# A change to a kernel

A Trainium2 kernel in Tile for eight cores. Each change is traced through the code before it is run; then its result is given, and at the end why.

## The inputs

From the reference program:

~~~python
D_MODEL = 1024
BATCH = 1
SEQ = 256
DEPTH = 2
GRID_W = 64
CTX_LEN = 256
HEAD_DIM = 128
FNET_GROUPS = 4
FNET_GROUP_DIM = 64
FNET_WIDTH = FNET_GROUPS * FNET_GROUP_DIM
GQA_Q_HEADS = 6
GQA_KV_HEADS = 2
GQA_GROUP = GQA_Q_HEADS // GQA_KV_HEADS
AB_IN_WIDTH = FNET_WIDTH + (GQA_Q_HEADS + 2 * GQA_KV_HEADS) * HEAD_DIM
AB_OUT_WIDTH = FNET_WIDTH + GQA_Q_HEADS * HEAD_DIM
ROPE_THETA = 10000.0
Q_BLOCK = 128
NA_HEADS = 8
NA_WIDTH = NA_HEADS * HEAD_DIM
NA_KH = 8
NA_KW = 16
NA_ROWS_PER_BLOCK = Q_BLOCK // GRID_W
NEG_INF = -1e30
N_EXPERTS = 64
TOP_K = 8
EXPERT_DIM = 256
SHARED_DIM = 256
ROUTE_SCALE = 2.5
MOE_BLOCK = 128
DN_ALPHA = (2 * DEPTH) ** 0.25
DN_BETA = (8 * DEPTH) ** -0.25
N_EVEN = (DEPTH + 1) // 2
N_ODD = DEPTH // 2
LN_EPS = 1e-6
RMS_EPS = 1e-6
kernel_name = "hybrid_fourier_gqa_natten_moe_deepnorm"
_drawn_inputs = setup_float32
def setup_float32(seed: int = 0) -> dict:
    key = jax.random.key(0)
    ks = iter(jax.random.split(key, 32))
    D = D_MODEL
    def nrm(shape, scale):
        return jax.random.normal(next(ks), shape, jnp.float32) * scale
    return {
        "x": nrm((BATCH, SEQ, D), 1.0),
        "c": nrm((BATCH, D), 1.0),
        "ctx": nrm((BATCH, CTX_LEN, D), 1.0),
        "c_ctx": nrm((D,), 1.0),
        "w_mod": nrm((DEPTH, D, 6 * D), 0.5 * D ** -0.5),
        "b_mod": nrm((DEPTH, 6 * D), 0.02),
        "ln1_g": 1.0 + nrm((DEPTH, D), 0.05),
        "ln1_b": nrm((DEPTH, D), 0.02),
        "ln2_g": 1.0 + nrm((DEPTH, D), 0.05),
        "ln2_b": nrm((DEPTH, D), 0.02),
        "ab_w_in": nrm((N_EVEN, D, AB_IN_WIDTH), D ** -0.5),
        "ab_w_fnet": nrm((N_EVEN, FNET_GROUPS, FNET_GROUP_DIM, FNET_GROUP_DIM), FNET_GROUP_DIM ** -0.5),
        "ab_q_norm": 1.0 + nrm((N_EVEN, HEAD_DIM), 0.05),
        "ab_k_norm": 1.0 + nrm((N_EVEN, HEAD_DIM), 0.05),
        "ab_w_out": nrm((N_EVEN, AB_OUT_WIDTH, D), AB_OUT_WIDTH ** -0.5 * DN_BETA),
        "na_w_in": nrm((N_ODD, D, 3 * NA_WIDTH), D ** -0.5),
        "na_rpb": nrm((N_ODD, NA_HEADS, 2 * NA_KH - 1, 2 * NA_KW - 1), 0.5),
        "na_w_out": nrm((N_ODD, NA_WIDTH, D), NA_WIDTH ** -0.5 * DN_BETA),
        "moe_w_router": nrm((DEPTH, D, N_EXPERTS), D ** -0.5),
        "moe_bias": nrm((DEPTH, N_EXPERTS), 0.01),
        "moe_w_gate": nrm((DEPTH, N_EXPERTS, D, EXPERT_DIM), D ** -0.5),
        "moe_w_up": nrm((DEPTH, N_EXPERTS, D, EXPERT_DIM), D ** -0.5),
        "moe_w_down": nrm((DEPTH, N_EXPERTS, EXPERT_DIM, D), EXPERT_DIM ** -0.5 * DN_BETA),
        "sh_w_gate": nrm((DEPTH, D, SHARED_DIM), D ** -0.5),
        "sh_w_up": nrm((DEPTH, D, SHARED_DIM), D ** -0.5),
        "sh_w_down": nrm((DEPTH, SHARED_DIM, D), SHARED_DIM ** -0.5 * DN_BETA),
    }
def setup_float32(seed=0):
    import zlib
    import numpy as np
    out = dict(_drawn_inputs(seed))
    spreads = {}
    factors = {'ctx': 3.64, 'ab_q_norm': 8.0, 'ab_k_norm': 8.0, 'na_rpb': 8.0}
    for name, (base, spread) in spreads.items():
        noise = np.random.default_rng([zlib.crc32(name.encode()), seed]).standard_normal(out[name].shape)
        drawn = base * np.exp(spread * noise) if base else spread * noise
        out[name] = __import__('jax').numpy.asarray(drawn.astype(out[name].dtype))
    for name, factor in factors.items():
        out[name] = (out[name] * factor).astype(out[name].dtype)
    return out
def setup_inputs():
    return {k: jnp.asarray(v).astype(jnp.bfloat16) for k, v in setup_float32(0).items()}
~~~

## The kernel

This version passes the check below. Parts that the changes do not touch are left out, as marked.

~~~python
import numpy as np
import ml_dtypes
import concourse.bass as bass
import concourse.tile as tile
from concourse import mybir
F32 = mybir.dt.float32
BF = mybir.dt.bfloat16
I32 = mybir.dt.int32
U32 = mybir.dt.uint32
AF = mybir.ActivationFunctionType
OP = mybir.AluOpType
AX = mybir.AxisListType
RG = [list(range(8))]
CHUNK = 128
ALL8 = ("core_a", "core_b", "hbm")
ALPHA = float((2 * 2) ** 0.25)
SCALE = float(128 ** -0.5)
BF_NP = ml_dtypes.bfloat16
def input_shard_spec():
    return {
        "w_mod": (None, None, ALL8),
        "b_mod": (None, ALL8),
        "moe_w_gate": (None, ALL8, None, None),
        "moe_w_up": (None, ALL8, None, None),
        "moe_w_down": (None, ALL8, None, None),
        "na_rpb": (None, ALL8, None, None),
    }
# ... lines 28 to 65 left out
    inc = ((col[None] >= st[:, None]) & (col[None] < st[:, None] + 16)).astype(np.float32)
# ... lines 67 to 85 left out
def kernel(tc, ins, outs):
# ... lines 87 to 90 left out
    with ExitStack() as st:
# ... lines 92 to 96 left out
        wk = phase.enter_context(tc.sbuf_pool(name="wkA", bufs=1))
        wk2 = phase.enter_context(tc.sbuf_pool(name="wkA2", bufs=2))
        psp = st.enter_context(tc.psum_pool(name="psp", bufs=8))
        def PS(name="ps"):
            return psp.tile([128, 512], F32, tag="ps", name=name)
        def PSB(name="psb"):
            return psp.tile([128, 1024], BF, tag="ps", name=name)
        def T(shape, dt, name, pool=con, **kw):
            return pool.tile(shape, dt, name=name, **kw)
        mult, add, sub = OP.mult, OP.add, OP.subtract
        V, S, G, P = nc.vector, nc.scalar, nc.gpsimd, nc.tensor
        pid = nc.sync.partition_id()
        pid = nc.sync.snap(pid)
        def after(dma, inst):
            tc.add_manual_dep(dma.ins, inst.ins.name,
                              mybir.DependencyInfo(mybir.DependencyClass.Sync, mybir.DependencyReason.DATA),
                              reason="load order")
        chain, gates, deep = [], [None], [2]
        def bulk(dst, src, gate=None):
            d = nc.sync.dma_start(dst, src)
            if gate is not None:
                gates[0] = gate
            if gates[0] is not None:
                after(d, gates[0])
            if len(chain) >= deep[0]:
                after(d, chain[-deep[0]])
            chain.append(d)
            return d
# ... lines 125 to 131 left out
        GUB, DNB = 8, 8
        def gutile(shape, name):
            return wpool.tile(shape, BF, tag="gu", name=name, bufs=GUB)
        wmod = [None, None]
        wmod[0] = [gutile([128, 8, 384], f"wmod0_{i}") for i in range(2)]
# ... lines 137 to 156 left out
        zero = T([128, 1024], BF, "zero")
# ... lines 158 to 161 left out
        hdram = [nc.dram_tensor(f"hrows{l}", [8, 64 // (l + 1), 1024], BF) for l in range(2)]
        ydram = [[nc.dram_tensor(f"yrows{l}_{i}", [512 // (l + 1) + 128, 1024], BF) for i in range(2)] for l in range(2)]
# ... lines 164 to 175 left out
        nc.sync.dma_start(win[2][:, 4:8], wsrc[:, 4:8, 1024:1536])
        def load_front(gate):
            nc.sync.dma_start(trig[:], tabs["trig"][bass.ds(pid * 128, 128), :].rearrange("p (c d) -> p c d", c=2))
            nc.sync.dma_start(perm[:], tabs["perm"][:, :])
            bulk(win[0][:], wsrc[:, :, 0:512], gate=gate)
            bulk(win[1][:], wsrc[:, :, 512:1024])
            nc.sync.dma_start(ft[:], tabs["ft"][bass.ds(pid * 64, 64), :].rearrange("p (c d) -> p c d", c=8))
            nc.sync.dma_start(bd[:], tabs["bd"][:, :].rearrange("p (c d) -> p c d", c=2))
            nc.sync.dma_start(wfn[:], ins["ab_w_fnet"][0].rearrange("(a g) c d -> (g c) a d", g=2))
        def load_attn(gate):
            deep[0] = 3
            zero_rows(0, 0, gate)
# ... lines 188 to 200 left out
            for qr in range(4):
                ap = bass.AP(rpb_t[:].tensor, (7 - qr) * 31 - 48, [[1, 64], [31, 4], [1, 64]])
                nc.sync.dma_start(raw[(qr % 2) * 64:(qr % 2) * 64 + 64, qr // 2, :, :], ap)
        def zero_rows(l, i, gate=None):
            for h in range(2 // (l + 1)):
                bulk(ydram[l][i][h * 256:(h + 1) * 256, :].rearrange("(a p) d -> p a d", p=128),
                     zero[:].unsqueeze(1).broadcast_to([128, 2, 1024]), gate=gate if h == 0 else None)
        def load_shared(l, gate=None):
            gu = gutile([128, 8, 2, 256], f"sgu{l}")
            bulk(gu[:, :, 0, :], ins["sh_w_gate"][l].rearrange("(k p) n -> p k n", p=128), gate=gate)
            bulk(gu[:, :, 1, :], ins["sh_w_up"][l].rearrange("(k p) n -> p k n", p=128))
            dn = wpool.tile([128, 2, 1024], BF, tag="dn", bufs=DNB, name=f"sdn{l}")
            bulk(dn[:], ins["sh_w_down"][l].rearrange("(k p) n -> p k n", p=128))
            shw.append((gu, dn))
        def load_gu(l, e, gate=None):
            gu = gutile([128, 8, 2, 256], f"gu{l}_{e}")
            bulk(gu[:, :, 0, :], ins["moe_w_gate"][l, e].rearrange("(k p) n -> p k n", p=128), gate=gate)
            bulk(gu[:, :, 1, :], ins["moe_w_up"][l, e].rearrange("(k p) n -> p k n", p=128))
            moe_w[l].append([gu, None])
        def load_dn(l, e):
            dn = wpool.tile([128, 2, 1024], BF, tag="dn", bufs=DNB, name=f"dn{l}_{e}")
            bulk(dn[:], ins["moe_w_down"][l, e].rearrange("(k p) n -> p k n", p=128))
            moe_w[l][e][1] = dn
# ... lines 224 to 241 left out
        def lnvec(i, l):
            o = 16 + 16 * i + 8 * l
            return vT[:, o:o + 8]
        xoT = T([128, 8, 64], F32, "xoT")
        def x_transpose():
            ps = PSB("xops")
            for k in range(8):
                P.transpose(ps[:, k * 64:(k + 1) * 64], xo[:, k * 128:(k + 1) * 128], ident[0:64, 0:64])
            V.tensor_copy(xoT[:], ps[:, 0:512].rearrange("p (k t) -> p k t", k=8))
        modall = []
        def mod_mine(l):
            ps = PS(f"modps{l}")
            pv = ps[:, 0:12].rearrange("p (m s) -> p m s", s=2)
            for m in range(6):
                for k in range(8):
                    P.matmul(pv[:, m, :], lhsT=wmod[l][m // 3][:, k, (m % 3) * 128:(m % 3 + 1) * 128], rhs=scT[:, k, :],
                             start=(k == 0), stop=(k == 7))
            if l == 0:
                vp2 = PSB("vps2")
                P.transpose(vp2[:, 0:96], vec[:], ident[0:96, 0:96])
                V.tensor_copy(vT[:], vp2[:, 0:96])
            mine = T([128, 6, 2], F32, f"modmine{l}")
            mi = V.tensor_tensor(mine[:], pv, vT[:, 80 + 6 * l:86 + 6 * l].unsqueeze(2).broadcast_to([128, 6, 2]), add)
            return mine, mi
        def mod_vecs(l, al):
            mv = T([128, 6, 8, 2], F32, f"mv{l}")
            V.tensor_copy(mv[:].rearrange("p v k s -> p (v k) s"), al[:].rearrange("p r m s -> p (r m) s"))
            V.tensor_scalar(mv[:, 1], mv[:, 1], 1.0, None, add)
            return mv
        def folded(l, mv, vi, i, li, name):
            G_ = T([128, 8, 2], F32, f"G{name}")
            B_ = T([128, 8, 2], F32, f"B{name}")
            V.tensor_tensor(G_[:], mv[:, vi + 1], lnvec(i, li).unsqueeze(2).broadcast_to([128, 8, 2]), mult)
            V.tensor_tensor(B_[:], mv[:, vi + 1], lnvec(i + 1, li).unsqueeze(2).broadcast_to([128, 8, 2]), mult)
            V.tensor_tensor(B_[:], B_[:], mv[:, vi], add)
            return G_, B_
# ... lines 278 to 280 left out
        with tc.collective(replica_groups=RG, shared_outs=[al0[:]], sems=1) as cc:
            (rv,) = cc.sems
            inc = cc.remote_dma_broadcast_einops(al0[:], mine0[:], remote_sem=rv, repeat="R p m s -> S p R m s")
            cc.wait_inc(rv, inc, acquire=[al0[:]])
        x_transpose()
        mv0 = mod_vecs(0, al0)
        def modulate(dst, srct, mv, n_s, w):
            for s in range(n_s):
                sl = slice(s * w, (s + 1) * w)
                tmp = wrk.tile([128, 8, w], F32, tag="modtmp", name="modtmp")
                V.tensor_tensor(tmp[:], srct[:, :, sl], mv[:, 1, :, s:s + 1].broadcast_to([128, 8, w]), mult)
                V.tensor_tensor(dst[:, :, sl], tmp[:], mv[:, 0, :, s:s + 1].broadcast_to([128, 8, w]), add)
# ... lines 293 to 296 left out
        def rsqrt_newton(dst, v, shape, its=2):
            yi = wrk.tile(shape, I32, tag=f"rsi{shape[1]}", name="rsi")
            t = wrk.tile(shape, F32, tag=f"rst{shape[1]}", name="rst")
            V.tensor_scalar(yi[:], v.bitcast(I32), 1, None, OP.logical_shift_right)
            V.tensor_scalar(yi[:], yi[:], -1.0, float(0x5F3759DF), mult, add)
            y = yi[:].bitcast(F32)
            for i in range(its):
                V.tensor_tensor(t[:], y, y, mult)
                V.scalar_tensor_tensor(t[:], t[:], -0.5, v, mult, mult)
                o = dst if i == its - 1 else y
                V.scalar_tensor_tensor(o, t[:], 1.5, y, add, mult)
        def project(ps, heads):
            for i, h in enumerate(heads):
                c0 = 256 + 128 * h
                j, o = c0 // 512, c0 % 512
                for k in range(8):
                    P.matmul(ps[:, i * 64:(i + 1) * 64], lhsT=win[j][:, k, o:o + 128], rhs=hoT[:, k, :],
                             start=(k == 0), stop=(k == 7))
        def rope(psv, nh, gain, name):
            g = T([128, 2, nh, 32], F32, f"{name}g", pool=wk)
            V.tensor_scalar(g[:].rearrange("p s h t -> p h s t"), psv.rearrange("p h (s t) -> p h s t", s=2),
                            gain, None, mult)
            rp = PS("rot")
            P.matmul(rp[:, 0:nh * 32], lhsT=perm[:], rhs=g[:, 0], start=True, stop=True)
            t1 = T([128, nh, 32], F32, f"{name}t1", pool=wk)
            V.tensor_tensor(t1[:], rp[:, 0:nh * 32].rearrange("p (h t) -> p h t", h=nh),
                            trig[:, 1:2, :].broadcast_to([128, nh, 32]), mult)
            V.tensor_tensor(g[:, 0], g[:, 0], trig[:, 0:1, :].broadcast_to([128, nh, 32]), mult)
            return g, t1
# ... lines 326 to 346 left out
        with tc.collective(replica_groups=RG, shared_outs=[kall[:]], sems=1) as cc:
            (rv,) = cc.sems
            inc = cc.remote_dma_broadcast_einops(kall[:], kown[:], remote_sem=rv, repeat="R p h t -> S p R h t")
            cc.wait_inc(rv, inc, acquire=[kall[:]])
        pvf = PS("pvf")
        for k in range(8):
# ... lines 353 to 359 left out
        with tc.collective(replica_groups=RG, shared_outs=[vfa[:]], sems=1) as cc:
            (rv,) = cc.sems
            inc = cc.remote_dma_broadcast_einops(vfa[:], vfo[:], remote_sem=rv, repeat="R p c -> S p R c")
            cc.wait_inc(rv, inc, acquire=[vfa[:]])
        pq = PS("pq")
        project(pq, range(6))
# ... lines 366 to 413 left out
        for cc_ in range(2):
# ... lines 415 to 418 left out
            A = wk2.tile([128, 128], BF, tag="fA", name="fA")
            S.copy(A[:], ps[:, 0:128])
            p2 = PS("fd")
            P.matmul(p2[:, 0:64], lhsT=mm[:, cc_, 0, :], rhs=A[:, 0:64], start=True, stop=False)
            P.matmul(p2[:, 0:64], lhsT=mm[:, cc_, 1, :], rhs=A[:, 64:128], start=False, stop=True)
            S.copy(oT[:, cc_, :], p2[:, 0:64])
        ptss = []
        def p_trans(i):
            pt = PSB("pt")
            for r in range(8):
                P.transpose(pt[0:64, r * 96:(r + 1) * 96], pbs[i][:, r, :], ident[0:96, 0:96])
            pts = wk2.tile([64, 8, 96], BF, tag="pts", name="pts")
            V.tensor_copy(pts[:], pt[0:64, 0:768].rearrange("p (a q) -> p a q", a=8))
            ptss.append(pts)
        p_trans(0)
        for i in range(4):
# ... lines 435 to 442 left out
        def softmax_rows(sview, np_, n, scale):
            mx = wk2.tile([128, 1], F32, tag="mx", name="mx")[0:np_]
            V.tensor_reduce(mx[:], sview, axis=AX.X, op=OP.max)
            nm = wk2.tile([128, 1], F32, tag="nm", name="nm")[0:np_]
            V.tensor_scalar(nm[:], mx[:], -scale, None, mult)
            sm = wk2.tile([128, 1], F32, tag="sm", name="sm")[0:np_]
            pe = wk2.tile([128, n], F32, tag=f"pe{n}", name="pe")[0:np_]
            S.activation(pe[:], sview, AF.Exp, bias=nm[:], scale=scale, accum_out=sm[:])
            V.reciprocal(sm[:], sm[:])
            pb_ = wk2.tile([128, n], BF, tag=f"pb{n}", name="pbf")[0:np_]
            V.tensor_scalar(pb_[:], pe[:], sm[:], None, mult)
            return pb_
        def proj_out(w, oT_, nt):
            ps = PS("yps")
            pv = ps[:, 0:8 * nt].rearrange("p (k t) -> p k t", k=8)
            for dk in range(8):
                for c_ in range(8):
                    P.matmul(pv[:, dk, :], lhsT=w[:, c_, dk * 128:(dk + 1) * 128], rhs=oT_[:, c_, :],
                             start=(c_ == 0), stop=(c_ == 7))
            return pv
        def layernorm(yv, xres, mv, gi, nt, ns):
            w = nt // ns
            z = wrk.tile([128, 8, nt], F32, tag=f"z{nt}", name="z", bufs=1)
            for s in range(ns):
                sl = slice(s * w, (s + 1) * w)
                V.tensor_tensor(z[:, :, sl], yv[:, :, sl], mv[:, gi, :, s:s + 1].broadcast_to([128, 8, w]), mult)
            V.scalar_tensor_tensor(z[:], xres[:], ALPHA, z[:], mult, add)
            zz = wrk.tile([128, 8, 2, nt], BF, tag=f"zz{nt}", name="zz", bufs=1)
            S.activation(zz[:, :, 1, :], z[:], AF.Square)
            V.tensor_copy(zz[:, :, 0, :], z[:])
            ps = PS("lnps")
            for k in range(8):
                P.matmul(ps[:, 0:2 * nt], lhsT=ones[:], rhs=zz[:, k, :, :], start=(k == 0), stop=(k == 7))
            mean = wrk.tile([128, nt], F32, tag=f"mean{nt}", name="mean", bufs=1)
            V.tensor_copy(mean[:], ps[:, 0:nt])
            var = wrk.tile([128, nt], F32, tag=f"var{nt}", name="var", bufs=1)
            V.tensor_tensor(var[:], mean[:], mean[:], mult)
            V.scalar_tensor_tensor(var[:], ps[:, nt:2 * nt], 1e-6, var[:], add, sub)
            V.tensor_scalar(var[:], var[:], 1e-6, None, OP.max)
            rstd = wrk.tile([128, nt], F32, tag=f"rstd{nt}", name="rstd", bufs=1)
            rsqrt_newton(rstd[:], var[:], [128, nt])
            xn = wrk.tile([128, 8, nt], F32, tag=f"xn{nt}", name="xn", bufs=1)
            V.tensor_tensor(xn[:], z[:], mean[:].unsqueeze(1).broadcast_to([128, 8, nt]), sub)
            V.tensor_tensor(xn[:], xn[:], rstd[:].unsqueeze(1).broadcast_to([128, 8, nt]), mult)
            return xn
        def affine(dst, xn, g, b, nt, ns, eng=None):
            eng = eng or V
            w = nt // ns
            for s in range(ns):
                sl = slice(s * w, (s + 1) * w)
                tmp = wrk.tile([128, 8, w], F32, tag=f"aff{w}", name="aff", bufs=1)
                eng.tensor_tensor(tmp[:], xn[:, :, sl], g(s).broadcast_to([128, 8, w]), mult)
                eng.tensor_tensor(dst[:, :, sl], tmp[:], b(s).broadcast_to([128, 8, w]), add)
        def gather_tok(src, nt, name):
            al = T([128, 8, 8, nt], BF, name, pool=wk, tag="tok8")
            with tc.collective(replica_groups=RG, shared_outs=[al[:]], sems=1) as cc:
                (rv,) = cc.sems
                inc = cc.remote_dma_broadcast_einops(al[:], src[:], remote_sem=rv, repeat="R p k t -> S p R k t")
                cc.wait_inc(rv, inc, acquire=[al[:]])
            return al
        def moe(l, h2f, nt, more=None, tail_loads=None, extra=None, done_hook=None, rs_hook=None):
            NT = 8 * nt
            NC = NT // 128
            h2 = T([128, 8, nt], BF, f"h2_{l}")
            V.tensor_copy(h2[:], h2f[:])
            lo = T([128, 8, nt], BF, f"h2lo{l}", pool=wk)
            V.tensor_tensor(lo[:], h2f[:], h2[:], sub)
            ps = PSB("htp")
            for k in range(8):
                P.transpose(ps[0:nt, k * 128:(k + 1) * 128], h2[:, k, :], ident[:])
            htok = T([nt, 1024], BF, f"htok{l}", pool=wk)
            S.copy(htok[:], ps[0:nt, :])
            hd = hdram[l]
            gall = T([8, 8, nt], BF, f"gall{l}")
            with tc.collective(replica_groups=RG, shared_outs=[hd[:, :, :], gall[:]], sems=2) as cc:
                inc0 = cc.remote_dma_broadcast_einops(hd[:, :, :], htok[:], remote_sem=cc.sems[0], repeat="R t d -> S R t d")
                ps = PS("rt")
                for j, hh in enumerate((h2, lo)):
                    for k in range(8):
                        P.matmul(ps[0:nt, 0:64], lhsT=hh[:, k, :], rhs=wr[l][:, k, :], start=(j == 0 and k == 0), stop=(j == 1 and k == 7))
                sc = T([nt, 64], F32, f"sc{l}")
                S.activation(sc[:], ps[0:nt, 0:64], AF.Tanh, scale=0.5)
# ... lines 525 to 528 left out
                t8 = T([nt, 8], F32, f"t8{l}")
                V.max(t8[:], se[:])
                mr = T([nt, 64], F32, f"mr{l}")
                V.match_replace(mr[:], t8[:], se[:], -1e30)
                V.tensor_tensor(mr[:], mr[:], se[:], OP.not_equal)
                V.tensor_tensor(sc[:], sc[:], mr[:], mult)
                sm = T([nt, 1], F32, f"gsm{l}")
# ... lines 536 to 542 left out
                V.tensor_copy(gT[:], ps[0:64, 0:nt])
                inc1 = cc.remote_dma_broadcast_einops(gall[:], gT[:], remote_sem=cc.sems[1], rearrange="R (S e) t -> S e R t")
                cc.wait_inc(cc.sems[1], inc1, acquire=[gall[:]])
                cc.wait_inc(cc.sems[0], inc0, acquire=[hd[:, :, :]])
            gv = gall[:].rearrange("p r t -> p (r t)")
            pg_ = PSB("gaT")
# ... lines 549 to 551 left out
            mk = T([128, NC, 8], BF, f"mk{l}", pool=wk)
            mi = V.tensor_scalar(mk[:], pgv, 0.0, None, OP.is_gt)
            if more is not None:
                more(mi)
            V.tensor_copy(rtab[:, 0:NC, :, 3], pgv)
            pp = PS("posT")
            for c_ in range(NC):
                for j in range(c_ + 1):
                    P.matmul(pp[:, c_ * 8:(c_ + 1) * 8], lhsT=(tri if j == c_ else one1)[:], rhs=mk[:, j, :],
                             start=(j == 0), stop=(j == c_))
            cps = PS("cnt")
            for c_ in range(NC):
                P.matmul(cps[:, 0:8], lhsT=one1[:], rhs=mk[:, c_, :], start=(c_ == 0), stop=(c_ == NC - 1))
            posT = T([128, NC, 8], F32, f"posT{l}", pool=wk)
            V.tensor_tensor(posT[:], pp[:, 0:8 * NC].rearrange("p (a b) -> p a b", a=NC), mk[:], mult)
            yds = ydram[l]
            def onehot(pos):
                A = wk2.tile([128, NC, 128], BF, tag="oneh", name="oneh", bufs=3)
                for c_ in range(NC):
                    V.tensor_scalar(A[:, c_, :], iota[:], pos(c_), None, OP.is_equal)
                return A
            def slots(ohs, rhss, name):
                n = len(ohs)
                pl = PS("pl")
                for j in range(n):
                    for c_ in range(NC):
                        P.matmul(pl[:, 4 * j:4 * j + 4], lhsT=ohs[j][:, c_, :], rhs=rhss[j](c_), start=(c_ == 0), stop=(c_ == NC - 1))
                lf = T([128, n, 4], F32, f"lf{name}", pool=wk)
                V.tensor_copy(lf[:].rearrange("p a b -> p (a b)"), pl[:, 0:4 * n])
                gi = T([128, n], U32, f"gi{name}", pool=wk)
                glist.append(V.tensor_tensor(gi[:], lf[:, :, 0], lf[:, :, 1], add))
                V.scalar_tensor_tensor(lf[:, :, 0], lf[:, :, 2], base[:, 2 * l + 1:2 * l + 2], lf[:, :, 0], mult, add)
                si = T([128, n], U32, f"si{name}", pool=wk)
                V.scalar_tensor_tensor(si[:], lf[:, :, 0], base[:, 2 * l:2 * l + 1], lf[:, :, 1], add, add)
                return [(gi[:, j:j + 1], si[:, j:j + 1], lf[:, j, 3:4]) for j in range(n)]
            xgall = T([128, 9, 1024], BF, f"xg{l}", pool=wk, tag="xg")
            def gather(gi, e):
                xg = xgall[:, e, :]
                G.indirect_dma_start(out=xg, out_offset=None, in_=hd[:, :, :].rearrange("r t d -> (r t) d"),
                                     in_offset=bass.IndirectOffsetOnAxis(gi, 0))
                return xg
            def tr(xg):
                pt = PSB("xgT")
                for k in range(8):
                    P.transpose(pt[:, k * 128:(k + 1) * 128], xg[:, k * 128:(k + 1) * 128], ident[:])
                ptv = pt[:].rearrange("p (k t) -> p k t", k=8)
                xa = wk2.tile([128, 4, 128], BF, tag="xTa", name="xTa", bufs=2)
                xb = wk2.tile([128, 4, 128], BF, tag="xTb", name="xTb", bufs=2)
                S.copy(xa[:], ptv[:, 0:4])
                V.tensor_copy(xb[:], ptv[:, 4:8])
                return xa, xb
            def up(x, gu):
                pg = PS("g")
                for j in range(2):
                    for hc in range(2):
                        o = (2 * j + hc) * 128
                        for k in range(8):
                            P.matmul(pg[:, o:o + 128], lhsT=gu[:, k, j, hc * 128:(hc + 1) * 128], rhs=x[k // 4][:, k % 4, :],
                                     start=(k == 0), stop=(k == 7))
                sl_ = wk2.tile([128, 256], BF, tag="silu", name="silu")
                S.activation(sl_[:], pg[:, 0:256], AF.Silu)
                act = wk2.tile([128, 2, 128], BF, tag="act", name="act")
                V.tensor_tensor(act[:].rearrange("p a t -> p (a t)"), sl_[:], pg[:, 256:512], mult)
                return act
            def down(act, dn, si, ga, yd):
                ob = wk2.tile([128, 1024], BF, tag="ob", name="ob", bufs=3)
                for half in range(2):
                    po = PS("dn")
                    for hc in range(2):
                        P.matmul(po[:], lhsT=act[:, hc, :], rhs=dn[:, hc, half * 512:(half + 1) * 512], start=(hc == 0), stop=(hc == 1))
                    if half == 0:
                        S.activation(ob[:, 0:512], po[:], AF.Copy, scale=ga)
                    else:
                        obs.append(V.tensor_scalar(ob[:, 512:1024], po[:], ga, None, mult))
                G.indirect_dma_start(out=yd[:, :], out_offset=bass.IndirectOffsetOnAxis(si, 0),
                                     in_=ob[:], in_offset=None, compute_op=add)
            def overflow():
                cnt = T([128, 8], F32, f"cnt{l}", pool=wk)
                V.tensor_copy(cnt[:], cps[:, 0:8])
                c8 = T([128, 8], F32, f"c8{l}", pool=wk)
                V.max(c8[:], cnt[:])
                flag = T([128, 1], F32, f"flag{l}", pool=wk)
                if l == 0:
                    V.scalar_tensor_tensor(flag[:], c8[:, 0:1], -float(CHUNK), c8[:, 1:2], add, OP.max)
                    V.tensor_scalar(flag[:], flag[:], CHUNK + 0.5, None, OP.is_gt)
                else:
                    V.tensor_scalar(flag[:], c8[:, 0:1], CHUNK + 0.5, None, OP.is_gt)
                flagi = T([1, 1], I32, f"flagi{l}", pool=wk)
                V.tensor_copy(flagi[:], flag[0:1, :])
                if l == 0:
                    ci8 = T([128, 8], U32, f"ci8{l}", pool=wk)
                    V.max_index(ci8[:], c8[:], cnt[:])
                    ohx = T([128, 1, 8], F32, f"ohx{l}", pool=wk)
                    V.tensor_scalar(ohx[:, 0, :], cnt[:], c8[:, 0:1], None, OP.is_equal)
                    t3 = T([128, NC, 8], F32, f"t3{l}", pool=wk)
                    V.tensor_tensor(t3[:], posT[:], ohx[:].broadcast_to([128, NC, 8]), mult)
                    posx = T([128, NC], F32, f"posx{l}", pool=wk)
                    V.tensor_reduce(posx[:], t3[:], axis=AX.X, op=add)
                    posxb = T([128, NC], F32, f"posxb{l}", pool=wk)
                    V.tensor_scalar(posxb[:], posx[:], -float(CHUNK), None, add)
                    V.tensor_tensor(t3[:], rtab[:, 0:NC, :, 3], ohx[:].broadcast_to([128, NC, 8]), mult)
                    V.tensor_reduce(posx[:], t3[:], axis=AX.X, op=add)
                    nfl = T([128, 1], F32, f"nfl{l}", pool=wk)
                    V.tensor_scalar(nfl[:], flag[:], -1.0, 1.0, mult, add)
                    rtx = T([128, NC, 4], BF, f"rtx{l}", pool=wk)
                    V.tensor_copy(rtx[:], rtab[:, 0:NC, 0, :])
                    V.tensor_scalar(rtx[:, :, 3], posx[:], nfl[:], None, mult)
                    ex = nc.sync.value_load(ci8[0:1, 0:1], min_val=0, max_val=7)
                    gux = gutile([128, 8, 2, 256], "gux")
                    bulk(gux[:, :, 0, :], ins["moe_w_gate"][l, bass.ds(ex, 1)].rearrange("e (k p) n -> p (e k) n", p=128))
                    bulk(gux[:, :, 1, :], ins["moe_w_up"][l, bass.ds(ex, 1)].rearrange("e (k p) n -> p (e k) n", p=128))
                    dnx = wpool.tile([128, 2, 1024], BF, tag="dn", bufs=DNB, name="dnx")
                    bulk(dnx[:], ins["moe_w_down"][l, bass.ds(ex, 1)].rearrange("e (k p) n -> p (e k) n", p=128))
                if l == 0:
                    return flagi, posxb, rtx, gux, dnx
                return flagi, None, None, None, None
            lists, xgs, xts, acts, glist, obs = [], [], [], [], [], []
            for bi, es in enumerate(((0,), (1, 2), (3, 4), (5, 6, 7))):
                ohs = [onehot(lambda c_, e=e: posT[:, c_, e:e + 1]) for e in es]
                lists += slots(ohs, [lambda c_, e=e: rtab[:, c_, e, :] for e in es], f"{l}_{bi}")
                for e in es:
                    xgs.append(gather(lists[e][0], e))
                if bi == 1:
                    flagi, posxb, rtx, gux, dnx = overflow()
                    if tail_loads is not None:
                        tail_loads()
                if bi == 1 and extra is not None:
                    al_x = T([128, 8, 6, 2], F32, "modall1")
            wts = [tuple(w) for w in moe_w[l]]
            if l == 0:
                A = onehot(lambda c_: posxb[:, c_:c_ + 1])
                lists += slots([A], [lambda c_: rtx[:, c_, :]], f"{l}_x")
                xgs.append(gather(lists[8][0], 8))
                wts.append((gux, dnx))
            NX = len(wts)
            def step(e):
                if e + 2 < NX:
                    xts.append(tr(xgs[e + 2]))
                if 0 <= e + 1 < NX:
                    acts.append(up(xts[e + 1], wts[e + 1][0]))
                if e >= 0:
                    down(acts[e], wts[e][1], lists[e][1], lists[e][2], yds[1 if e == 8 else e % 2])
            for e in range(-2, NX - 1):
                step(e)
            last = 1
            rs = T([128, 8, 1024], BF, f"rs{l}", pool=wpool, tag="wout")[0:2 * nt]
            incs = []
            def send(cc, i):
                incs.append(cc.remote_dma_broadcast_einops(rs[i * nt:(i + 1) * nt], yds[i][0:NT, :], remote_sem=cc.sems[i],
                                                           rearrange="R (S t) d -> S t R d", sizes={"t": nt}))
            xo_ = []
            if extra is not None:
                xo_ = [al_x[:]]
            with tc.collective(replica_groups=RG, shared_outs=[rs[:]] + xo_, sems=2 + len(xo_)) as cc:
                if NX == 9:
                    send(cc, 0)
                step(NX - 1)
                if done_hook is not None:
                    done_hook(obs[-1])
                sgu, sdn = shw[l]
                pgs = PS("shg")
                for j in range(2):
                    for hc in range(2):
                        for k in range(8):
                            P.matmul(pgs[:, (2 * j + hc) * nt:(2 * j + hc + 1) * nt], lhsT=sgu[:, k, j, hc * 128:(hc + 1) * 128],
                                     rhs=h2[:, k, :], start=(k == 0), stop=(k == 7))
                ssl = T([128, 2 * nt], BF, f"ssl{l}", pool=wk)
                S.activation(ssl[:], pgs[:, 0:2 * nt], AF.Silu)
                sact = T([128, 2, nt], BF, f"sact{l}", pool=wk)
                V.tensor_tensor(sact[:].rearrange("p a t -> p (a t)"), ssl[:], pgs[:, 2 * nt:4 * nt], mult)
                fl = nc.values_load(flagi[:], min_val=0, max_val=1)
                with tc.If(fl > 0):
                    with tc.For_i(0, 8) as ei:
                        guf, dnf = wts[0]
                        for j, nm in enumerate(("moe_w_gate", "moe_w_up")):
                            nc.sync.dma_start(guf[:, :, j, :], ins[nm][l, bass.ds(ei, 1)].rearrange("e (k p) n -> p (e k) n", p=128))
                        nc.sync.dma_start(dnf[:], ins["moe_w_down"][l, bass.ds(ei, 1)].rearrange("e (k p) n -> p (e k) n", p=128))
                        for ch in range(1, NT // CHUNK):
                            pf = wk2.tile([128, NC, 1], F32, tag="pf", name="pf", bufs=1)
                            V.tensor_scalar(pf[:], posT[:, :, bass.ds(ei, 1)], -float(CHUNK * ch), None, add)
                            rf = wk2.tile([128, NC, 4], BF, tag="rf", name="rf", bufs=1)
                            V.tensor_copy(rf[:], rtab[:, 0:NC, bass.ds(ei, 1), :].rearrange("p a b c -> p (a b) c"))
                            ((gi, si, ga),) = slots([onehot(lambda c_: pf[:, c_, :])], [lambda c_: rf[:, c_, :]], f"{l}_f{ch}")
                            down(up(tr(gather(gi, 0)), guf), dnf, si, ga, yds[last])
                if NX == 8:
                    send(cc, 0)
                send(cc, 1)
                if extra is not None:
                    mine_x = extra(al_x)
                    inc2 = cc.remote_dma_broadcast_einops(al_x[:], mine_x[:], remote_sem=cc.sems[2], repeat="R p m s -> S p R m s")
                    cc.wait_inc(cc.sems[2], inc2, acquire=[al_x[:]])
                for i in range(2):
                    j = (1 - last, last)[i]
                    cc.wait_inc(cc.sems[j], incs[i], acquire=[rs[j * nt:(j + 1) * nt]])
            S.activation(warm[:], onec[0:1, :], AF.Exp)
            if rs_hook is not None:
                rseen = T([1, 1], BF, f"rseen{l}")
                rs_hook(V.tensor_copy(rseen[:], rs[0:1, 0, 0:1]))
            ps = PS("rsum")
            for dk in range(8):
                o = ps[:, dk * nt:(dk + 1) * nt]
                for hc in range(2):
                    P.matmul(o, lhsT=sdn[:, hc, dk * 128:(dk + 1) * 128], rhs=sact[:, hc, :], start=(hc == 0), stop=False)
                for r in range(8):
                    P.matmul(o, lhsT=rs[:, r, dk * 128:(dk + 1) * 128], rhs=stk[l][:], start=False, stop=(r == 7))
            return ps[:, 0:8 * nt].rearrange("p (k t) -> p k t", k=8)
        psr = PS("flipps")
        P.matmul(psr[:], lhsT=flip[:], rhs=raw[:].rearrange("p a b c -> p (a b c)"), start=True, stop=True)
        rawf = psr[:].rearrange("p (a b c) -> p a b c", a=2, b=4)
        for qc in range(2):
            bt = wk2.tile([128, 4, 64], F32, tag="bt", name="bt")
# ... lines 763 to 767 left out
        xn = layernorm(yv, xoT, mv, 2, 64, 2)
        h2 = T([128, 8, 64], F32, "h2f_0")
        affine(h2, xn, lambda s: G2[:, :, s:s + 1], lambda s: B2[:, :, s:s + 1], 64, 2)
        x1 = T([128, 8, 64], F32, "x1_0")
        affine(x1, xn, lambda s: lnvec(0, 0).unsqueeze(2), lambda s: lnvec(1, 0).unsqueeze(2), 64, 1, eng=G)
        phase.close()
        wk = phase.enter_context(tc.sbuf_pool(name="wkB", bufs=1))
        wk2 = phase.enter_context(tc.sbuf_pool(name="wkB2", bufs=2))
        wout2 = []
        wna = []
        def load_e(l, e, gate=None):
            load_gu(l, e, gate=gate)
            load_dn(l, e)
        for e in range(4):
            load_e(0, e)
        deep[0] = 2
        zero_rows(0, 1)
        src1 = ins["w_mod"][1].rearrange("(k p) n -> p k n", p=128)
        def load_mod1(hh):
            for h2_ in range(2):
                c0 = hh * 384 + h2_ * 192
                bulk(wmod[1][hh][:, :, h2_ * 192:(h2_ + 1) * 192], src1[:, :, c0:c0 + 192])
        def loads_routed(gate):
            for e in range(4, 8):
                load_e(0, e, gate if e == 4 else None)
        def loads_tail():
            wmod[1] = [gutile([128, 8, 384], f"wmod1_{i}") for i in range(2)]
            load_mod1(0)
            load_mod1(1)
        def loads_done(gate):
            load_shared(0, gate)
        def loads_rs(gate):
            wna.append(gutile([128, 8, 3, 128], "wna"))
            for j in range(3):
                bulk(wna[0][:, :, j, :], ins["na_w_in"][0].rearrange("(k p) n -> p k n", p=128)[:, :, bass.ds(pid * 128 + j * 1024, 128)], gate=gate)
            load_e(1, 0)
            load_e(1, 1)
            wo2 = ins["na_w_out"][0].rearrange("(k p) n -> p k n", p=128)
            wout2.append(wpool.tile([128, 8, 1024], BF, tag="wout", name="wout2"))
            for q in range(4):
                bulk(wout2[0][:, 2 * q:2 * q + 2], wo2[:, 2 * q:2 * q + 2])
        def mod_extra(al1):
            mine1, _ = mod_mine(1)
            mod1.append(al1)
            return mine1
        mod1 = []
        ff = moe(0, h2, 64, loads_routed, loads_tail, extra=mod_extra, done_hook=loads_done, rs_hook=loads_rs)
        mv1 = mod_vecs(1, mod1[0])
        V.tensor_scalar(mv1[:, 4], mv1[:, 4], 1.0, None, add)
        G2_1, B2_1 = folded(1, mv1, 3, 0, 1, "2_1")
        G3, B3 = folded(1, mv1, 0, 2, 0, "3")
        xn = layernorm(ff, x1, mv, 5, 64, 2)
        hl = T([128, 8, 64], BF, "hl")
        affine(hl, xn, lambda s: G3[:, :, s:s + 1], lambda s: B3[:, :, s:s + 1], 64, 2)
        x2l = T([128, 8, 32], F32, "x2l")
        affine(x2l, xn[:, :, 0:32], lambda s: lnvec(2, 0).unsqueeze(2), lambda s: lnvec(3, 0).unsqueeze(2), 32, 1)
        wna = wna[0]
        mv, G2, B2 = mv1, G2_1, B2_1
        phase.close()
        wk = phase.enter_context(tc.sbuf_pool(name="wkC", bufs=1))
        wk2 = phase.enter_context(tc.sbuf_pool(name="wkC2", bufs=2))
        ha = gather_tok(hl, 64, "ha")
        hseen = T([1, 1], BF, "hseen")
        hsync = V.tensor_copy(hseen[:], ha[0:1, 0, 0, 0:1])
        for e in range(2, 8):
            load_e(1, e, hsync if e == 2 else None)
            if e == 4:
                zero_rows(1, 0)
                zero_rows(1, 1)
        load_shared(1)
        psq, psk = PS("nq"), PS("nk")
        for k in range(8):
            P.matmul(psq[:, 0:256], lhsT=wna[:, k, 0, :], rhs=ha[:, :, k, 0:32], start=(k == 0), stop=(k == 7))
        for k in range(8):
            P.matmul(psk[:], lhsT=wna[:, k, 1, :], rhs=ha[:, :, k, :], start=(k == 0), stop=(k == 7))
        nq = T([128, 256], BF, "nqs", pool=wk)
        nk_ = T([128, 512], BF, "nks", pool=wk)
# ... lines 845 to 848 left out
        for k in range(8):
            P.matmul(psv[:], lhsT=wna[:, k, 2, :], rhs=ha[:, :, k, :], start=(k == 0), stop=(k == 7))
        nvT = T([128, 512], BF, "nvT", pool=wk)
        S.copy(nvT[:], psv[:])
# ... lines 853 to 857 left out
        for qc in range(2):
            ps = PS("nsc")
            P.matmul(ps[:], lhsT=nq[:, qc * 128:(qc + 1) * 128], rhs=nk_[:], start=True, stop=True)
            sb = wk2.tile([128, 512], F32, tag="nsb", name="nsb")
            V.scalar_tensor_tensor(sb[:], ps[:], SCALE, bias[:, qc].rearrange("p r s t -> p (r s t)"), mult, add)
# ... lines 863 to 872 left out
        oT1 = T([128, 8, 32], BF, "oT1")
        with tc.collective(replica_groups=RG, shared_outs=[oT1[:]], sems=1) as cc:
            (rv,) = cc.sems
            inc = cc.remote_dma_broadcast_einops(oT1[:], no[:], remote_sem=rv, rearrange="R p (S t) -> S p R t")
            cc.wait_inc(rv, inc, acquire=[oT1[:]])
        yv = proj_out(wout2[0], oT1, 32)
        xn = layernorm(yv, x2l, mv, 2, 32, 1)
        h2 = T([128, 8, 32], F32, "h2f_1")
        affine(h2, xn, lambda s: G2[:, :, s:s + 1], lambda s: B2[:, :, s:s + 1], 32, 1)
        x3 = T([128, 8, 32], F32, "x3")
        affine(x3, xn, lambda s: lnvec(0, 1).unsqueeze(2), lambda s: lnvec(1, 1).unsqueeze(2), 32, 1, eng=G)
        phase.close()
        wk = phase.enter_context(tc.sbuf_pool(name="wkD", bufs=1))
        wk2 = phase.enter_context(tc.sbuf_pool(name="wkD2", bufs=2))
        ff = moe(1, h2, 32)
        xn = layernorm(ff, x3, mv, 5, 32, 1)
        xf = T([128, 8, 32], BF, "xf")
        affine(xf, xn, lambda s: lnvec(2, 1).unsqueeze(2), lambda s: lnvec(3, 1).unsqueeze(2), 32, 1)
        ps = PSB("fin")
        for k in range(8):
# ... lines 893 to 895 left out
        fin = T([32, 8, 1024], BF, "fin", pool=wpool, tag="wout")
        with tc.collective(replica_groups=RG, shared_outs=[fin[:]], sems=1) as cc:
            (rv,) = cc.sems
            inc = cc.remote_dma_broadcast_einops(fin[:], xr[:], remote_sem=rv, repeat="R p d -> S p R d")
            cc.wait_inc(rv, inc, acquire=[fin[:]])
        nc.sync.dma_start(out[0].rearrange("(r p) d -> p r d", r=8), fin[:])
~~~

## The check

Each version is built for the chip and then run in the instruction-level simulator with its race detector on. The run must end, and the outputs must be finite and agree with the reference within bounds. A version can fail by a data race, a semaphore race, a deadlock, NaN or inf, wrong values, a read of memory that it has not written, or a refusal by the build. The simulator fills memory that was never written with NaN and refuses most reads of bytes that still belong to an earlier tile. Tile gives a tile its slot at its first write; tiles of one tag take their slots in the order in which the code first writes them, while other ready work may be reordered; a deadlock over slots is found when the kernel is built. The race detector takes semaphore waits and drains, with what follows from them, as order. Queue order serves between TensorE's matmuls and transposes, except in the row-tile case below; on another engine it does not order a compute instruction's write after an earlier compute instruction's read, whatever the distance. It also counts as data races, when nothing orders them, two engines on one PSUM bank and 32-partition quadrant, reads included; two matmuls from different row tiles of one tiling mode into one bank and quadrant; and two Pool instructions in which different Q7 cores both read or both write the same 16 partitions, the cores being counted from each operand's start partition. A wait on an engine's compute instruction covers its earlier compute instructions. Most reads of SBUF or PSUM bytes last written under another tensor's name are refused, padding included.

## Change 1, to the kernel above

~~~diff
--- before.py
+++ after.py
@@ -500,7 +500,7 @@
                 inc = cc.remote_dma_broadcast_einops(al[:], src[:], remote_sem=rv, repeat="R p k t -> S p R k t")
                 cc.wait_inc(rv, inc, acquire=[al[:]])
             return al
-        def moe(l, h2f, nt, more=None, tail_loads=None, extra=None, done_hook=None, rs_hook=None):
+        def moe(l, h2f, nt, more=None, tail_loads=None, done_hook=None, rs_hook=None):
             NT = 8 * nt
             NC = NT // 128
             h2 = T([128, 8, nt], BF, f"h2_{l}")
@@ -600,13 +600,16 @@
                 S.copy(xa[:], ptv[:, 0:4])
                 V.tensor_copy(xb[:], ptv[:, 4:8])
                 return xa, xb
-            def up(x, gu):
+            def up(x, gu, reg=None):
+                sh = (lambda a: a) if reg is None else (lambda a: a.shape_from_register(reg))
                 pg = PS("g")
+                if reg is not None:
+                    P.matmul(pg[:], lhsT=zero[0:1, 0:128], rhs=zero[0:1, 0:512], start=True, stop=True)
                 for j in range(2):
                     for hc in range(2):
                         o = (2 * j + hc) * 128
                         for k in range(8):
-                            P.matmul(pg[:, o:o + 128], lhsT=gu[:, k, j, hc * 128:(hc + 1) * 128], rhs=x[k // 4][:, k % 4, :],
+                            P.matmul(sh(pg[:, o:o + 128]), lhsT=gu[:, k, j, hc * 128:(hc + 1) * 128], rhs=sh(x[k // 4][:, k % 4, :]),
                                      start=(k == 0), stop=(k == 7))
                 sl_ = wk2.tile([128, 256], BF, tag="silu", name="silu")
                 S.activation(sl_[:], pg[:, 0:256], AF.Silu)
@@ -636,6 +639,12 @@
                     V.tensor_scalar(flag[:], flag[:], CHUNK + 0.5, None, OP.is_gt)
                 else:
                     V.tensor_scalar(flag[:], c8[:, 0:1], CHUNK + 0.5, None, OP.is_gt)
+                cl = T([1, 9], F32, f"cl{l}", pool=wk)
+                V.tensor_copy(cl[:, 0:8], cnt[0:1, :])
+                V.tensor_scalar(cl[:, 8:9], c8[0:1, 0:1], -float(CHUNK), None, add)
+                cli = T([1, 9], I32, f"cli{l}", pool=wk)
+                V.tensor_scalar(cli[:], cl[:], 1.0, float(CHUNK), OP.max, OP.min)
+                widths.append(cli)
                 flagi = T([1, 1], I32, f"flagi{l}", pool=wk)
                 V.tensor_copy(flagi[:], flag[0:1, :])
                 if l == 0:
@@ -665,7 +674,7 @@
                 if l == 0:
                     return flagi, posxb, rtx, gux, dnx
                 return flagi, None, None, None, None
-            lists, xgs, xts, acts, glist, obs = [], [], [], [], [], []
+            lists, xgs, xts, acts, glist, obs, widths = [], [], [], [], [], [], []
             for bi, es in enumerate(((0,), (1, 2), (3, 4), (5, 6, 7))):
                 ohs = [onehot(lambda c_, e=e: posT[:, c_, e:e + 1]) for e in es]
                 lists += slots(ohs, [lambda c_, e=e: rtab[:, c_, e, :] for e in es], f"{l}_{bi}")
@@ -675,8 +684,6 @@
                     flagi, posxb, rtx, gux, dnx = overflow()
                     if tail_loads is not None:
                         tail_loads()
-                if bi == 1 and extra is not None:
-                    al_x = T([128, 8, 6, 2], F32, "modall1")
             wts = [tuple(w) for w in moe_w[l]]
             if l == 0:
                 A = onehot(lambda c_: posxb[:, c_:c_ + 1])
@@ -684,27 +691,28 @@
                 xgs.append(gather(lists[8][0], 8))
                 wts.append((gux, dnx))
             NX = len(wts)
+            regs = []
+            for e in range(NX):
+                n = nc.tensor.value_load(widths[0][0:1, e:e + 1], min_val=1, max_val=CHUNK)
+                r = nc.tensor.shape_register(e)
+                nc.tensor.move_shape([r], [[(1, n)]])
+                regs.append(r)
             def step(e):
                 if e + 2 < NX:
                     xts.append(tr(xgs[e + 2]))
                 if 0 <= e + 1 < NX:
-                    acts.append(up(xts[e + 1], wts[e + 1][0]))
+                    acts.append(up(xts[e + 1], wts[e + 1][0], regs[e + 1]))
                 if e >= 0:
-                    down(acts[e], wts[e][1], lists[e][1], lists[e][2], yds[1 if e == 8 else e % 2])
+                    down(acts[e], wts[e][1], lists[e][1], lists[e][2], yds[e % 2])
             for e in range(-2, NX - 1):
                 step(e)
-            last = 1
+            order = (1, 0) if l == 0 else (0, 1)
             rs = T([128, 8, 1024], BF, f"rs{l}", pool=wpool, tag="wout")[0:2 * nt]
-            incs = []
+            incs = {}
             def send(cc, i):
-                incs.append(cc.remote_dma_broadcast_einops(rs[i * nt:(i + 1) * nt], yds[i][0:NT, :], remote_sem=cc.sems[i],
-                                                           rearrange="R (S t) d -> S t R d", sizes={"t": nt}))
-            xo_ = []
-            if extra is not None:
-                xo_ = [al_x[:]]
-            with tc.collective(replica_groups=RG, shared_outs=[rs[:]] + xo_, sems=2 + len(xo_)) as cc:
-                if NX == 9:
-                    send(cc, 0)
+                incs[i] = cc.remote_dma_broadcast_einops(rs[i * nt:(i + 1) * nt], yds[i][0:NT, :], remote_sem=cc.sems[i],
+                                                         rearrange="R (S t) d -> S t R d", sizes={"t": nt})
+            with tc.collective(replica_groups=RG, shared_outs=[rs[:]], sems=2) as cc:
                 step(NX - 1)
                 if done_hook is not None:
                     done_hook(obs[-1])
@@ -732,17 +740,11 @@
                             rf = wk2.tile([128, NC, 4], BF, tag="rf", name="rf", bufs=1)
                             V.tensor_copy(rf[:], rtab[:, 0:NC, bass.ds(ei, 1), :].rearrange("p a b c -> p (a b) c"))
                             ((gi, si, ga),) = slots([onehot(lambda c_: pf[:, c_, :])], [lambda c_: rf[:, c_, :]], f"{l}_f{ch}")
-                            down(up(tr(gather(gi, 0)), guf), dnf, si, ga, yds[last])
-                if NX == 8:
-                    send(cc, 0)
-                send(cc, 1)
-                if extra is not None:
-                    mine_x = extra(al_x)
-                    inc2 = cc.remote_dma_broadcast_einops(al_x[:], mine_x[:], remote_sem=cc.sems[2], repeat="R p m s -> S p R m s")
-                    cc.wait_inc(cc.sems[2], inc2, acquire=[al_x[:]])
-                for i in range(2):
-                    j = (1 - last, last)[i]
-                    cc.wait_inc(cc.sems[j], incs[i], acquire=[rs[j * nt:(j + 1) * nt]])
+                            down(up(tr(gather(gi, 0)), guf), dnf, si, ga, yds[order[1]])
+                for i in order:
+                    send(cc, i)
+                for i in order:
+                    cc.wait_inc(cc.sems[i], incs[i], acquire=[rs[i * nt:(i + 1) * nt]])
             S.activation(warm[:], onec[0:1, :], AF.Exp)
             if rs_hook is not None:
                 rseen = T([1, 1], BF, f"rseen{l}")
@@ -791,32 +793,36 @@
             for e in range(4, 8):
                 load_e(0, e, gate if e == 4 else None)
         def loads_tail():
+            load_shared(0)
+        def loads_rs(gate):
             wmod[1] = [gutile([128, 8, 384], f"wmod1_{i}") for i in range(2)]
+            gates[0] = gate
             load_mod1(0)
             load_mod1(1)
-        def loads_done(gate):
-            load_shared(0, gate)
-        def loads_rs(gate):
             wna.append(gutile([128, 8, 3, 128], "wna"))
             for j in range(3):
-                bulk(wna[0][:, :, j, :], ins["na_w_in"][0].rearrange("(k p) n -> p k n", p=128)[:, :, bass.ds(pid * 128 + j * 1024, 128)], gate=gate)
+                bulk(wna[0][:, :, j, :], ins["na_w_in"][0].rearrange("(k p) n -> p k n", p=128)[:, :, bass.ds(pid * 128 + j * 1024, 128)])
             load_e(1, 0)
             load_e(1, 1)
             wo2 = ins["na_w_out"][0].rearrange("(k p) n -> p k n", p=128)
             wout2.append(wpool.tile([128, 8, 1024], BF, tag="wout", name="wout2"))
             for q in range(4):
                 bulk(wout2[0][:, 2 * q:2 * q + 2], wo2[:, 2 * q:2 * q + 2])
-        def mod_extra(al1):
+        ff = moe(0, h2, 64, loads_routed, loads_tail, rs_hook=loads_rs)
+        def mod_layer1():
             mine1, _ = mod_mine(1)
-            mod1.append(al1)
-            return mine1
-        mod1 = []
-        ff = moe(0, h2, 64, loads_routed, loads_tail, extra=mod_extra, done_hook=loads_done, rs_hook=loads_rs)
-        mv1 = mod_vecs(1, mod1[0])
-        V.tensor_scalar(mv1[:, 4], mv1[:, 4], 1.0, None, add)
-        G2_1, B2_1 = folded(1, mv1, 3, 0, 1, "2_1")
-        G3, B3 = folded(1, mv1, 0, 2, 0, "3")
+            al1 = T([128, 8, 6, 2], F32, "modall1")
+            with tc.collective(replica_groups=RG, shared_outs=[al1[:]], sems=1) as cc:
+                (rv,) = cc.sems
+                inc = cc.remote_dma_broadcast_einops(al1[:], mine1[:], remote_sem=rv, repeat="R p m s -> S p R m s")
+                cc.wait_inc(rv, inc, acquire=[al1[:]])
+            mv1 = mod_vecs(1, al1)
+            V.tensor_scalar(mv1[:, 4], mv1[:, 4], 1.0, None, add)
+            G2_1, B2_1 = folded(1, mv1, 3, 0, 1, "2_1")
+            G3, B3 = folded(1, mv1, 0, 2, 0, "3")
+            return mv1, G2_1, B2_1, G3, B3
         xn = layernorm(ff, x1, mv, 5, 64, 2)
+        mv1, G2_1, B2_1, G3, B3 = mod_layer1()
         hl = T([128, 8, 64], BF, "hl")
         affine(hl, xn, lambda s: G3[:, :, s:s + 1], lambda s: B3[:, :, s:s + 1], 64, 2)
         x2l = T([128, 8, 32], F32, "x2l")
~~~

### Trace

1. Hunks in order.
 - `moe` signature: `extra` goes.
 - `up`: optional `reg`; a K=1 zero matmul over the whole bank `pg`; output and moving operand take a register shape.
 - `overflow`: new `cl` [1,9] F32, `cli` [1,9] I32 in `wk`, appended to `widths`.
 - The list line adds `widths`; `al_x` goes.
 - Before `step`: nine (l=0) or eight (l=1) `value_load`s and `move_shape`s on TensorE. `step` passes `regs[e + 1]`; `down` targets `yds[e % 2]`.
 - `last` becomes `order`, `incs` a dict; the early `send(cc, 0)` and the third semaphore go.
 - After the fallback: both sends, then both waits.
 - Outside: `load_shared(0)` moves to `loads_tail`, wmod1 loads move to `loads_rs`, and `mod_layer1` gets its own collective. Tags touched in `wpool`: gu, dn.

2. Widths. `cnt` is the copy of `cps`, from matmuls with `one1`. `V.tensor_copy(cl[:, 0:8], cnt[0:1, :])` writes columns 0 to 7, and `cl[:, 8:9]` gets `c8[0:1, 0:1]` minus 128. All nine columns are written before `V.tensor_scalar(cli[:], cl[:], 1.0, float(CHUNK), OP.max, OP.min)`. A count of 0 gives 1, 60 gives 60, 150 gives 128. For l=0, column 8 with maximum 150 gives 22; with maximum 100 it gives -28, clamped to 1. For l=1 column 8 is not loaded. The values are small integers, so fp32 to int32 is exact, and they meet `min_val=1, max_val=CHUNK`. `widths` is bound before the batch loop calls `overflow()` at bi == 1.

3. Is a needed token cut? The one-hot compares `posT` with `iota`, and `posT` is a running count per expert, so the filled slots are the first ones. If positions run from 1, is the count one short? That turns on `iota` and `tri`, in left-out lines. The printed `mk` product leaves 0 for unselected tokens, so positions must begin at 1 and `iota` must match positions 1 to 128 for 128 slots. Slot j then holds position j+1, and count n fills columns 0 to n-1: the width exactly. Slot 8 holds positions 129 upwards, n = max - 128, also exact.

4. Columns n to 127 of `pg`. The added `P.matmul(pg[:], lhsT=zero[0:1, 0:128], rhs=zero[0:1, 0:512], start=True, stop=True)` writes 128 partitions by 512 fp32, exactly one bank, with zeros. The four groups at o = 0, 128, 256, 384 each start with `start=(k == 0)`. Does that clear earlier data? The Trainium skill's PSUM page says the first matmul clears written-bits over the bank, not data, and overwrites only what it names. For n = 60, group 0 writes columns 0..59 and 60..127 stay 0; the start at o=128 clears bits only, and group 0 is complete by then. Silu of 0 times 0 is 0, so `act` is finite and fully written. Empty slots have gate 0 through `lf[:, j, 3:4]`, so `ob` is 0 there. The read `pg[:, 0:256]` meets no unwritten byte.

5. Does the K=1 matmul race with the K=128 ones? It uses the first row tile of a narrow mode; the following ones span all rows. The race rule speaks of different row tiles of one tiling mode, which these are not. The layer-1 `rsum` chain already mixes K=128 (`sdn`) and K=64 (`rs` cut to 64 partitions) in one bank, so mixed row heights in one bank are met there too. The TensorE page states that matmuls start and complete in program order. Other engines touch `pg` only after the last matmul, or before the slot was handed over. No conflict is shown.

6. `zero` operands. `zero` is [128, 1024] BF in `con`; its fill lies in the left-out lines near 157. `zero_rows` sends it to DRAM as zeros, so it must be written long before. Both slices begin at partition 0 and are bf16. Legal.

7. Register operands. Both `sh(pg[:, o:o + 128])` and `sh(x[k // 4][:, k % 4, :])` are a partition dimension and one unit-step run of 128, matching `[[(1, n)]]`. The stationary operand stays 128 columns. Indices 0..8 are used in layer 0 and 0..7 again in layer 1. Could layer 1 overwrite a register still needed? Its counts come from routing on layer-0 results, and the move is on the same engine, so all layer-0 `up` matmuls have completed. How many shape registers TensorE has the Trainium skill does not say; nine remains a risk, not a finding. The fallback calls `up` without `reg` and takes the old path with full widths.

8. TensorE blocks at `value_load` until `cli` is written. `cli` needs `cps`, TensorE work that comes before, and VectorE work. It needs no weight load or slot freed by a later step. No cycle.

9. gu slots, 8 of them. Layer 0 experts gu0_0..gu0_7 fill all eight. The next first writes are gux, then sgu0 (was wmod1_0, wmod1_1, sgu0). gu0_0 is held by `guf, dnf = wts[0]` until the fallback. gux takes gu0_1's place after `up(1)`; sgu0 gu0_2's after `up(2)`. Their DMAs on SP wait there; weights for `up(1)` to `up(7)` are earlier in the chain, so these can finish. `up(8)` needs gux, and nothing behind it is needed for gux.
 dn likewise: dnx after `down(1)`, sdn0 after `down(2)`. `down(1)` needs `up(1)` and, of the dn tiles, dn0_1 only. Closed.

10. After `rs_hook`: wmod1_0, wmod1_1, wna, gu1_0, gu1_1 take five places, all experts being done. Then gu1_2..gu1_4 take three of those freed by gu0_0, gux, sgu0 (last read by the shared matmuls, before the hook). gu1_5 and gu1_6 take wmod1's two after `mod_mine(1)`, which is written before them and needs only the wmod1 DMAs. gu1_7 takes wna's after the QKV matmuls. sgu1 waits for gu1_1, freed by layer 1's `up(1)`; gu1_0 is held for the fallback. Behind sgu1 on the chain lies only sdn1. No cycle appears. The gate `gates[0] = gate` is set before `load_mod1`, so these loads start after `rseen`.

11. `yds`. Layer 0: e = 0, 2, 4, 6, 8 add to `yds[0]`, 1, 3, 5, 7 to `yds[1]`. `order = (1, 0)`, and the fallback adds to `yds[order[1]]` = `yds[0]`. Both sends now stand after step 8 and after the fallback, so neither can miss an addition by code order, which is tracked per DRAM tensor. Layer 1: fallback and step 7 both go to `yds[1]`, sent second. e=6 and e=8 both accumulate into `yds[0]` and are dependent writes; before, 7 and 8 stood so on `yds[1]`.

12. Semaphores. `send(cc, i)` uses `cc.sems[i]` and stores `incs[i]`; the waits name the same i and acquire rows i*nt to (i+1)*nt, together all 2*nt rows of `rs`. Removed waits: only sem 2 on `al_x`, replaced by `cc.wait_inc(rv, inc, acquire=[al1[:]])` in its own collective, before `mod_vecs(1, al1)` reads. `rseen` reads row 0 after both waits.

13. Names. `modall1` is made once, in `con`. `mod_mine(1)` reads wmod[1], assigned in `loads_rs` during `moe`. `mv1, G2_1, B2_1, G3, B3` come back before `affine(hl, ...)`. `shw[0]` is appended in `loads_tail` before `sgu, sdn = shw[l]`. `done_hook` defaults to None. No use of `last` or `al_x` is left. Growth is two nine-element tiles.

14. Weighing: no fault is met on the printed lines. The riskiest new access is the register-shaped write to `pg`, whose unwritten columns are closed by the zero matmul. The remaining doubt is builder support for nine shape registers and ordering of their moves. The forecast is a pass.

Verdict before the run: it passes the check (chance of passing: 73 in 100).

### Result

The version passed the check.

## Why change 1 passed

A near version read memory that it had not written, or went out of bounds:

~~~text
concourse.bass_interp.WorkerFailure: Worker process crashed during simulation: 1 (exit code 1), 2 (exit code 1), 3 (exit code 1), 4 (exit code 1), 5 (exit code 1), 6 (exit code 1), 7 (exit code 1), 8 (exit code 1)
Worker 1 raised RuntimeError: Attempt to read data for psum tensor g_1214 (id: 49) accessed memory that's potentially conflicting with
- flipps_628 (line 101, id: 33)
(The other workers' errors are in this exception's `raised`, and on stderr.)
~~~

From that version to this one:

~~~diff
--- before.py
+++ after.py
@@ -604,4 +604,6 @@
                 sh = (lambda a: a) if reg is None else (lambda a: a.shape_from_register(reg))
                 pg = PS("g")
+                if reg is not None:
+                    P.matmul(pg[:], lhsT=zero[0:1, 0:128], rhs=zero[0:1, 0:512], start=True, stop=True)
                 for j in range(2):
                     for hc in range(2):
@@ -792,7 +794,5 @@
                 load_e(0, e, gate if e == 4 else None)
         def loads_tail():
-            pass
-        def loads_done(gate):
-            load_shared(0, gate)
+            load_shared(0)
         def loads_rs(gate):
             wmod[1] = [gutile([128, 8, 384], f"wmod1_{i}") for i in range(2)]
@@ -809,5 +809,5 @@
             for q in range(4):
                 bulk(wout2[0][:, 2 * q:2 * q + 2], wo2[:, 2 * q:2 * q + 2])
-        ff = moe(0, h2, 64, loads_routed, loads_tail, done_hook=loads_done, rs_hook=loads_rs)
+        ff = moe(0, h2, 64, loads_routed, loads_tail, rs_hook=loads_rs)
         def mod_layer1():
             mine1, _ = mod_mine(1)
~~~

The easiest place to break was bank `pg`. Each `sh(pg[:, o:o + 128])` matmul writes only n columns, n being the expert's count (for slot 8, the largest count less 128) clamped to 1..128, yet `S.activation(sl_[:], pg[:, 0:256], AF.Silu)` and the product with `pg[:, 256:512]` read all 512. The line that keeps this right is `P.matmul(pg[:], lhsT=zero[0:1, 0:128], rhs=zero[0:1, 0:512], start=True, stop=True)`. It writes the bank under `pg`'s own name. The later `start=(k == 0)` matmuls clear written-bits, not data, as the Trainium skill's PSUM page states, so the other columns stay zero.

The near version lacked that matmul. Its message reports a read of psum tensor `g_1214` in memory conflicting with `flipps_628`, an earlier tile of tag "ps" that filled a whole bank (`P.matmul(psr[:]`). Some bytes in columns n to 127 of a group still carried that name. The message names no instruction; the Silu read is the likely one. The rule that decides is the checker's, as the message shows here: most reads of SBUF or PSUM bytes last written under another tensor's name are refused. The other two hunks move `load_shared(0)`, drop its gate and do not write `pg`.

On a chip. No chip run of this version is shown, and a pass in the simulator leaves that open.

The trace in hindsight. Step 4 decided it: it found the untouched columns, the whole-bank zero write and the start flag that clears bits but not data.

Step 12's "Removed waits: only sem 2 on `al_x`" holds only for the waits of the collectives. The change also drops the `done_hook` gate, by which `load_shared(0, gate)` waited for `obs[-1]`. Those loads now follow the gate already set and their slots' release, and nothing broke. Step 12's "`rseen` reads row 0 after both waits" is true of code order only: `cc.wait_inc` as called here executes nothing itself, and this read waits for the count whose `acquire` covers its bytes, so `rseen` waits for `cc.sems[0]` and not for `cc.sems[1]`.

Step 3 rested on unseen `iota` and `tri`, step 6 on the unseen fill of `zero`, and step 7's nine registers on a guess. For the check, the pass settles the register count, the K=1 matmul of step 5 and the slot cycles of steps 9 and 10.

To carry over. When matmuls are narrowed by a runtime shape, check that every PSUM column read afterwards was written earlier under that tile's name, and that later start flags clear only written-bits, not the filled data.
